# A change to a kernel

A Trainium2 kernel in raw Bass. Each change is traced through the code before it is run; then its result is given, and at the end why.

## The inputs

From the reference program:

~~~python
D_MODEL = 1024
BATCH = 1
SEQ = 256
DEPTH = 2
N_EVEN = (DEPTH + 1) // 2
N_ODD = DEPTH // 2
D_A = D_MODEL // 2
D_B = D_MODEL // 2
CONV_A = 31
CONV_B = 3
D_IN_EVEN = 2 * D_A + 3 * D_B
D_RNN = D_MODEL
RNN_BLOCK = 256
RNN_HEADS = D_RNN // RNN_BLOCK
CONV_C = 4
LRU_C = 8.0
N_EXPERTS = 16
N_EXPERT_GROUPS = 4
EXPERTS_PER_GROUP = N_EXPERTS // N_EXPERT_GROUPS
TOP_K = 2
D_EXPERT = D_MODEL
MOE_BLOCK = 128
LN_EPS = 1e-5
ALPHA = (2.0 * DEPTH) ** 0.25
BETA = (8.0 * DEPTH) ** -0.25
HEAD_DIM = 64
A_HEADS = 4
IDX_HEADS = 8
IDX_DIM = 64
DSA_TOPK_MAX = 256
DSA_IDX_SCALE = (IDX_HEADS ** -0.5) * (IDX_DIM ** -0.5)
B_HEADS = 4
MOBA_BLOCK = 256
MOBA_TOPK = 3
MOBA_Q_CHUNK = 64
C_HEADS = 8
Q_BLOCK = 128
D_FF = 2816
ROPE_THETA = 10000.0
RMS_EPS = 1e-6
A_WIDTH = A_HEADS * HEAD_DIM
B_WIDTH = B_HEADS * HEAD_DIM
C_WIDTH = C_HEADS * HEAD_DIM
MIX_WIDTH = A_WIDTH + B_WIDTH + C_WIDTH
IN_WIDTH = sum(IN_SIZES)
_drawn_inputs = setup_inputs
def setup_inputs(seed=0):
    out = dict(first_inputs(seed))
    for name, value in second_inputs(seed + 1).items():
        if name != "x":
            out[name + "_2"] = value
    return out
def setup_inputs(seed=0):
    import zlib
    import numpy as np
    out = dict(_drawn_inputs(seed))
    spreads = {}
    factors = {'even_a_ln_g': 2.682,
     'even_a_ln_b': 2.754,
     'odd_b_gate_a': 7.209,
     'odd_b_gate_x': 6.414,
     'a_q_norm_2': 6.952,
     'a_k_norm_2': 7.623,
     'b_q_norm_2': 7.714,
     'b_k_norm_2': 7.604,
     'c_q_norm_2': 6.119,
     'c_k_norm_2': 6.311}
    for name, (base, spread) in spreads.items():
        noise = np.random.default_rng([zlib.crc32(name.encode()), seed]).standard_normal(out[name].shape)
        drawn = base * np.exp(spread * noise) if base else spread * noise
        out[name] = __import__('jax').numpy.asarray(drawn.astype(out[name].dtype))
    for name, factor in factors.items():
        out[name] = (out[name] * factor).astype(out[name].dtype)
    return out
~~~

## The kernel

This version passes the check below. Parts that the changes do not touch are left out, as marked.

~~~python
from contextlib import ExitStack
import concourse.bass as bass
from concourse import mybir
ALU = mybir.AluOpType
ACT = mybir.ActivationFunctionType
AX = mybir.AxisListType.X
F32 = mybir.dt.float32
F32R = mybir.dt.float32r
I32 = mybir.dt.int32
P = 128
SEQ = 256
TB = SEQ // P
D = 1024
KC = D // P
SLOT = 2048
RAW_SLOTS = 6
SPLIT_SLOTS = 3
AHEAD = 3
DEPTH = 2
# ... lines 20 to 29 left out
NE = 16
NG = 4
EPG = NE // NG
CAP = 64
ROUNDS = SEQ // CAP
MOE_CHUNKS = 12
D_FF = 2816
FF_COLS = 256
FF_GROUPS = D_FF // FF_COLS
# ... lines 39 to 57 left out
C_ODD_IN = C_MOE0 + NE * MOE_CHUNKS
C_GATES = C_ODD_IN + 2 * (2 * D // 512)
# ... lines 60 to 80 left out
class N:
    def __init__(self, base, *terms):
        self.base, self.terms = base, terms
    def __add__(self, n):
        return N(self.base + n, *self.terms)
    def __sub__(self, n):
        return self + (-n)
    def times(self, m):
        return N(self.base * m, *[(r, k * m) for r, k in self.terms])
    def plus(self, reg, k):
        return N(self.base, *self.terms, (reg, k))
    @property
    def v(self):
        out = self.base
        for r, k in self.terms:
            out = r * k + out
        return out
# ... lines 98 to 103 left out
def build_program(nc, A, out, stop=99):
    ctx = ExitStack()
    with ctx:
        base = (nc.sbuf_base + 63) // 64 * 64
        place = [base]
        def at(name, shape, dt=F32):
            cols = 1
            for s in shape[1:]:
                cols *= s
            t = nc.alloc_sbuf_tensor_at(name, shape, dt, offset=place[0])
            place[0] += (cols * 4 + 31) // 32 * 32
            assert place[0] <= nc.sbuf_usable_end, name
            return t
        def sem(name):
            return ctx.enter_context(nc.semaphore(name))
# ... lines 119 to 124 left out
        ident = at("ident", [P, P])
        tri = at("tri", [P, 2 * P])
        tri_strict = at("tri_strict", [P, P])
        slot_ids = at("slot_ids", [P, ROUNDS, P])
# ... lines 129 to 143 left out
        std = at("std", [P, TB])
        rstd = at("rstd", [P, TB])
        nmr = at("nmr", [P, TB])
        sp8 = at("sp8", [P, 8])
        spt = at("spt", [P, 4, 8])
        head_gain = at("head_gain", [P, 6, HD])
        fb = at("fb", [P, C_HEADS])
        region = place[0]
        lng = at("lng", [P, D])
        lnb = at("lnb", [P, D])
        region1 = place[0]
        vrows = [at(f"vrows{i}", [P, P]) for i in range(len(VEC_SETS))]
        place[0] = region1
        u_even = at("u_even", [P, TB, EVEN_IN])
# ... lines 158 to 175 left out
        X_hi = at("X_hi", [P, TB, D], F32R)
        X_lo = at("X_lo", [P, TB, D], F32R)
        xe = at("xe", [P, KC, 2 * CAP], F32R)
        pick = at("pick", [P, TB, P], F32R)
        pickT = at("pickT", [P, SEQ], F32R)
        gslot = at("gslot", [P, 1])
        gb = at("gb", [CAP, 2, 512])
        ub = at("ub", [CAP, 2, 512])
        heT = at("heT", [P, KC, 2 * CAP], F32R)
        Y_hi = at("Y_hi", [P, D], F32R)
        Y_lo = at("Y_lo", [P, D], F32R)
# ... lines 187 to 191 left out
        rank = at("rank", [P, TB, NE])
        top2 = at("top2", [P, TB, NE])
        gscore = at("gscore", [P, TB, NG])
        grank = at("grank", [P, TB, NG])
        gcmp = at("gcmp", [P, TB, NG, NG])
        gcmp2 = at("gcmp2", [P, TB, NG, NG])
        chosen = at("chosen", [P, TB, NE])
        pos = at("pos", [P, TB, NE + 1])
        gate = at("gate", [P, TB, NE])
        count_max = at("count_max", [P, 1])
        count_i = at("count_i", [P, 1], I32)
        ov_raw = at("ov_raw", [P, D])
        ov_hi = at("ov_hi", [P, D], F32R)
        ov_lo = at("ov_lo", [P, D], F32R)
        place[0] = region
        xn = at("xn", [P, TB, D])
        sg = at("sg", [P, 2, 512])
        hb = at("hb", [P, 512])
# ... lines 210 to 215 left out
        QK = at("QK", [P, TB, 2560])
# ... lines 217 to 239 left out
        acc = ctx.enter_context(nc.psum_tensor("acc", [P, 4, 512], F32))
        W = ctx.enter_context(nc.psum_tensor("W", [P, 4, 512], F32))
        landed = [sem(f"landed{i}") for i in range(RAW_SLOTS)]
        hi_ready = sem("hi_ready")
        lo_ready = sem("lo_ready")
        used = sem("used")
        small_in = sem("small_in")
        consts = sem("consts")
        vec_ps = sem("vec_ps")
        vecs_ok = sem("vecs_ok")
        wr_ok = sem("wr_ok")
        xt_ps, xt_hi_s, xt_lo_s = sem("xt_ps"), sem("xt_hi_s"), sem("xt_lo_s")
        tm_act, tm_dve = sem("tm_act"), sem("tm_dve")
        ln_in = sem("ln_in")
        ln_mv, ln_std, ln_rs = sem("ln_mv"), sem("ln_std"), sem("ln_rs")
        ln_x1a, ln_x0, ln_x1 = sem("ln_x1a"), sem("ln_x0"), sem("ln_x1")
        x_ready = sem("x_ready")
        ev = {n: sem("ev_" + n) for n in ("pad", "sig", "a", "bx", "tp", "tr", "conv", "back", "mv", "std", "an", "an_ps", "silu", "done")}
        od = {n: sem("od_" + n) for n in ("pad", "tp", "tr", "xc", "hi", "lo", "gates", "ri", "nla", "exp", "m2", "sqrt", "h", "out_hi", "done", "sp", "sp2")}
        rt = {n: sem("rt_" + n) for n in ("xhi", "xlo", "logits", "max", "exp", "chosen", "ranks", "counts", "ready")}
        me = {n: sem("me_" + n) for n in ("pick", "ga", "xe", "pt", "pte", "gb", "g", "sg", "ub", "h", "tr", "hh", "hT", "yh", "y", "sc")}
        rm = {n: sem("rm_" + n) for n in ("ssa", "ssd", "std", "rs", "xa", "xd")}
# ... lines 262 to 268 stand in the diff
            return c.base % RAW_SLOTS
        def split_slot(c):
# ... lines 271 to 276 stand in the diff
            w = heads * HD
            src = proj[:, :, src_at:src_at + w].rearrange("p b (h d) -> p b h d", d=HD)
            dst = QK[:, :, dst_at:dst_at + w].rearrange("p b (h d) -> p b h d", d=HD)
            tmp = scratch[:, :, 0:w].rearrange("p b (h d) -> p b h d", d=HD)
            for b in range(TB):
                eng.tensor_tensor(dst[:, b], src[:, b], ropeC[:, b:b + 1, :].to_broadcast([P, heads, HD]), ALU.mult)
                for lo, hi in ((0, 32), (32, 0)):
# ... lines 284 to 292 stand in the diff
                if c.terms or c.base >= RAW_SLOTS:
                    sp.wait_ge(lo_ready, (c - (RAW_SLOTS - 1)).v)
                k, n = shape
                dst = raw[slot_of(c)][:, 0:k * n].rearrange("p (k n) -> p k n", k=k)
# ... lines 297 to 304 stand in the diff
                for k in range(KC):
                    load(c0 + k, rows(w, k * P, 1, 0, D), (1, D))
            def moe(layer, c0):
                with sp.Fori(0, NE) as e:
                    w1 = A["moe_w1"][layer, bass.ds(e, 1)].rearrange("a k n -> (a k) n")
                    w3 = A["moe_w3"][layer, bass.ds(e, 1)].rearrange("a k n -> (a k) n")
                    w2 = A["moe_w2"][layer, bass.ds(e, 1)].rearrange("a k n -> (a k) n")
                    c = N(c0).plus(e, MOE_CHUNKS)
                    i = 0
                    for n in range(2):
                        for w in (w1, w3):
                            for half in range(2):
                                load(c + i, rows(w, 512 * half, 4, 512 * n, 512), (4, 512))
                                i += 1
# ... lines 319 to 324 stand in the diff
                wd = A[f"ffn{which}_w_down_2"][bass.ds(l, 1)].rearrange("a k n -> (a k) n")
                def up(w, c, j):
                    src = w[:, bass.ds(j * FF_COLS, FF_COLS)].rearrange("(k p) n -> p k n", p=P)
                    load(c, src, (KC, FF_COLS))
                def down(c, j):
                    src = wd[bass.ds(j * FF_COLS, FF_COLS), :].rearrange("(k p) n -> p k n", p=P)
# ... lines 331 to 337 stand in the diff
                        up(wu, c + 1, i * 2 + (t + 1))
                        down(c + 2, i * 2 + t)
                down(c0 + (FF_CHUNKS - 1), FF_GROUPS - 1)
            projection(N(C_EVEN_IN), A["even_w_in"][0], EVEN_IN // 512, 512)
            out_projection(N(C_EVEN_OUT), A["even_w_out"][0])
# ... lines 343 to 349 stand in the diff
                out_projection(N(C_ODD_OUT), A["odd_w_out"][0])
            if stop >= 3:
                moe(1, C_MOE1)
            if stop >= 4:
                with sp.Fori(0, DEPTH) as l:
                    c0 = N(C_LAYERS).plus(l, LAYER_CHUNKS)
                    ffn(c0 + C_FFN1, l, 1)
                    w_in = A["w_in_2"][bass.ds(l, 1)].rearrange("a k n -> (a k) n")
                    w_out = A["w_out_2"][bass.ds(l, 1)].rearrange("a k n -> (a k) n")
                    projection(c0 + C_MIX_IN, w_in, IN_GROUPS, IN_COLS)
                    out_projection(c0 + C_MIX_OUT, w_out)
                    ffn(c0 + C_FFN2, l, 2)
                sp.wait_ge(x_ready, X_LAYERS + 3 * DEPTH)
            if stop < 4:
# ... lines 364 to 369 stand in the diff
        @block.gpsimd
        def _(pool):
            g = nc.gpsimd
            pool.dma_start(x[:], A["x"].rearrange("a (b p) d -> p (a b) d", p=P)).then_inc(small_in, 16)
            for i, names in enumerate(VEC_SETS):
                r = 0
                for name, n in names:
                    a = A[name]
                    dims = "abcd"[:len(a.shape)]
                    flat = a.rearrange(f"{' '.join(dims)} -> ({' '.join(dims)})")
# ... lines 380 to 382 left out
            pool.dma_start(wr[:], A["w_router"].rearrange("(k p) e -> p k e", p=P)).then_inc(small_in, 16)
            pool.dma_start(br[:], A["b_router"].partition_broadcast(P)).then_inc(small_in, 16)
            pool.dma_start(ropeC[:], A["rope_cos"].rearrange("(b p) d -> p b d", p=P)).then_inc(small_in, 16)
            pool.dma_start(ropeS[:], A["rope_sin"].rearrange("(b p) d -> p b d", p=P)).then_inc(small_in, 16)
            def load_ln(i):
                which, layer = 1 + i % 2, i // 2
                pool.dma_start(lng[:], A[f"ln{which}_g"][layer].partition_broadcast(P)).then_inc(ln_in, 16)
                pool.dma_start(lnb[:], A[f"ln{which}_b"][layer].partition_broadcast(P)).then_inc(ln_in, 16)
# ... lines 391 to 440 left out
        def _(act):
            s = nc.scalar
            def split(c, cols=SLOT):
                act.wait_ge(landed[slot_of(c)], landed_count(c).v)
                if c.terms or c.base >= SPLIT_SLOTS:
                    act.wait_ge(used, (c - (SPLIT_SLOTS - 1)).v)
                s.activation(w_hi[split_slot(c)][:, 0:cols], raw[slot_of(c)][:, 0:cols], ACT.Copy).then_inc(hi_ready, 1)
            def transposed(call, gain=None):
                for q in range(4):
                    act.wait_ge(xt_ps, (call.times(4) + (q + 1)).v)
                    if gain is None:
                        last = s.activation(xT_hi[:, 2 * q:2 * q + 2, :].rearrange("p a t -> p (a t)"), W[:, q, :], ACT.Copy)
                    else:
                        for kk in range(2):
                            last = s.activation(xT_hi[:, 2 * q + kk, :], W[:, q, kk * SEQ:(kk + 1) * SEQ], ACT.Copy,
                                                scale=gain(2 * q + kk))
                    last.then_inc(xt_hi_s, 1)
            def projection(c0, dst, groups, n):
                for j in range(groups):
                    split(c0 + (2 * j + AHEAD), n_after(c0 + (2 * j + AHEAD)))
                    act.wait_ge(used, (c0 + (2 * j + 2)).v)
                    s.activation(dst[:, 0, n * j:n * (j + 1)], W[:, (2 * j) % 4, 0:n], ACT.Copy).then_inc(tm_act, 1)
                    split(c0 + (2 * j + 1 + AHEAD), n_after(c0 + (2 * j + 1 + AHEAD)))
# ... lines 464 to 470 left out
            def layer_norm(i):
# ... lines 472 to 474 left out
                s.activation(x[:, 1, :], x[:, 1, :], ACT.Identity, bias=nmr[:, 1:2], scale=rstd[:, 1:2]).then_inc(ln_x1a, 1)
# ... lines 476 to 506 left out
            s.activation(xT_hi[:, 0:4, :], a2[:], ACT.Copy).then_inc(ev["silu"], 1)
# ... lines 508 to 516 left out
            def experts(layer, c0):
                i = layer
                transposed(N(1 + 2 * layer))
                s.activation(X_hi[:], x[:], ACT.Copy).then_inc(rt["xhi"], 1)
                act.wait_ge(rt["max"], i + 1)
                s.activation(prob[:], prob[:], ACT.Exp).then_inc(rt["exp"], 1)
                for half in range(2):
                    act.wait_ge(me["ga"], 34 * layer + half + 1)
                    s.activation(xe[:, 4 * half:4 * half + 4, :], W[:, 3, :], ACT.Copy).then_inc(me["xe"], 1)
                with act.Fori(0, NE) as e:
# ... lines 527 to 529 left out
                    def bottom(dst, bank, n, after, name):
                        act.wait_ge(used, (c + after).v)
                        s.activation(dst[:, n, :], W[CAP:P, bank, :], ACT.Copy).then_inc(me[name], 1)
                    def silu(n):
                        act.wait_ge(me["g"], (two + (n + 1)).v)
                        s.activation(gb[:, n, :], gb[:, n, :], ACT.Silu).then_inc(me["sg"], 1)
                    def hidden_hi(n):
                        act.wait_ge(me["tr"], (two + (n + 1)).v)
                        s.activation(heT[:, 4 * n:4 * n + 4, 0:CAP],
                                     W[:, 3, 256 * n:256 * n + 256].rearrange("p (k t) -> p k t", t=CAP),
                                     ACT.Copy).then_inc(me["hh"], 1)
# ... lines 541 to 545 left out
                    s.activation(gslot[:], W[:, 3, SEQ:SEQ + 1], ACT.Copy).then_inc(me["pte"], 1)
# ... lines 547 to 560 left out
                    hidden_hi(1)
                    split(c + 13)
                    for half in range(2):
                        act.wait_ge(me["ga"], (N(34 * layer + half + 3).plus(e, 2)).v)
                        s.activation(xe[:, 4 * half:4 * half + 4, :], W[:, 3, :], ACT.Copy).then_inc(me["xe"], 1)
                        if half == 0:
                            split(c + 14)
# ... lines 568 to 573 stand in the diff
            if stop >= 2:
                transposed(N(2))
                projection(N(C_ODD_IN), u_odd, 2 * D // 512, 512)
                act.wait_ge(od["pad"], 1)
                for i in range(8):
# ... lines 579 to 584 left out
                act.wait_ge(od["sp"], 1)
# ... lines 586 to 589 left out
                s.activation(xT_hi[:], xc[:], ACT.Copy).then_inc(od["hi"], 1)
# ... lines 591 to 602 left out
                s.activation(xT_hi[:], xc[:], ACT.Copy).then_inc(od["out_hi"], 1)
# ... lines 604 to 608 left out
            def rms(call):
# ... lines 610 to 613 left out
                s.activation(std[:], std[:], ACT.Sqrt, bias=rmeps[:], scale=1.0 / D).then_inc(rm["std"], 1)
                act.wait_ge(rm["rs"], (call + 1).v)
                s.activation(xn[:, 0, :], x[:, 0, :], ACT.Copy, scale=rstd[:, 0:1]).then_inc(rm["xa"], 1)
# ... lines 617 to 619 left out
            def ffn(c0, last):
                def silu(parity, consumed):
                    act.wait_ge(used, consumed.v)
                    s.activation(sg[:, parity, :], W[:, 2 * parity, :], ACT.Silu).then_inc(ff["sg"], 1)
# ... lines 624 to 642 left out
            def mixer(l, c0):
                lay = N(0, (l, 1))
                c = c0 + C_MIX_IN
                for j in range(IN_GROUPS):
                    split(c + (2 * j + 3), 4 * IN_COLS if 2 * j + 3 < 16 else D)
                    act.wait_ge(used, (c + (2 * j + 2)).v)
                    s.activation(proj[:, 0, IN_COLS * j:IN_COLS * (j + 1)], W[:, (2 * j) % 4, 0:IN_COLS],
                                 ACT.Copy).then_inc(tm_act, 1)
# ... lines 651 to 660 left out
                s.activation(hrs[:], hsum[:], ACT.Sqrt, bias=rmeps[:], scale=1.0 / HD).then_inc(mx["std"], 1)
# ... lines 662 to 668 left out
                s.activation(QK[:, :, 960:1024], QK[:, :, 896:960], ACT.Copy).then_inc(mx["dup"], 1)
                for i in range(0, 10, 2):
                    act.wait_ge(mx["qkt"], (lay.times(10) + (i + 1)).v)
# ... lines 672 to 709 left out
        def _(dve):
# ... lines 711 to 720 left out
            def transposed(call, gain=None):
                for q in range(4):
                    dve.wait_ge(xt_hi_s, (call.times(4) + (q + 1)).v)
                    hi = xT_hi[:, 2 * q:2 * q + 2, :].rearrange("p a t -> p (a t)").bitcast(F32)
                    lo = xT_lo[:, 2 * q:2 * q + 2, :].rearrange("p a t -> p (a t)")
                    if gain is None:
                        last = v.tensor_tensor(lo, W[:, q, :], hi, ALU.subtract)
                    else:
                        for kk in range(2):
                            cols = slice(kk * SEQ, (kk + 1) * SEQ)
# ... lines 731 to 733 left out
            def projection(c0, dst, groups, n):
                for j in range(groups):
                    rest(c0 + (2 * j + AHEAD), n_after(c0 + (2 * j + AHEAD)))
                    dve.wait_ge(used, (c0 + (2 * j + 2)).v)
                    v.tensor_copy(dst[:, 1, n * j:n * (j + 1)], W[:, (2 * j + 1) % 4, 0:n]).then_inc(tm_dve, 1)
                    rest(c0 + (2 * j + 1 + AHEAD), n_after(c0 + (2 * j + 1 + AHEAD)))
# ... lines 740 to 829 left out
            v.tensor_tensor(xT_lo[:, 0:4, :], a2[:], xT_hi[:, 0:4, :].bitcast(F32), ALU.subtract).then_inc(ev["done"], 1)
# ... lines 831 to 844 left out
            def experts(layer, c0):
                i = layer
                transposed(N(1 + 2 * layer))
                dve.wait_ge(rt["xhi"], i + 1)
                v.tensor_tensor(X_lo[:], x[:], X_hi[:].bitcast(F32), ALU.subtract).then_inc(rt["xlo"], 1)
                dve.wait_ge(rt["logits"], i + 1)
# ... lines 851 to 857 left out
                v.drain().then_inc(rt["max"], 1)
                dve.wait_ge(rt["exp"], i + 1)
# ... lines 860 to 878 left out
                v.drain().then_inc(rt["chosen"], 1)
# ... lines 880 to 886 left out
                dve.wait_ge(rt["ranks"], i + 1)
# ... lines 888 to 894 left out
                v.drain().then_inc(rt["ready"], 1)
                def pick_tokens(e):
                    for b in range(TB):
                        last = v.tensor_scalar(pick[:, b, :], slot_ids[:, 0, :], pos[:, b, e], None, ALU.is_equal)
                    last.then_inc(me["pick"], 1)
                pick_tokens(slice(0, 1))
                with dve.Fori(0, NE) as e:
# ... lines 902 to 907 left out
                    def hidden(bank, n):
# ... lines 909 to 911 left out
                        v.tensor_tensor(ub[:, n, :], ub[:, n, :], gb[:, n, :], ALU.mult).then_inc(me["h"], 1)
                    def hidden_lo(n):
                        dve.wait_ge(me["hh"], (two + (n + 1)).v)
                        v.tensor_tensor(heT[:, 4 * n:4 * n + 4, CAP:2 * CAP],
                                        W[:, 3, 256 * n:256 * n + 256].rearrange("p (k t) -> p k t", t=CAP),
                                        heT[:, 4 * n:4 * n + 4, 0:CAP].bitcast(F32), ALU.subtract).then_inc(me["hT"], 1)
                    rest(c + 3)
                    rest(c + 4)
                    add_bottom(gb, 0, 0, "gb").then_inc(me["g"], 1)
# ... lines 921 to 925 left out
                    add_bottom(gb, 2, 1, "gb").then_inc(me["g"], 1)
# ... lines 927 to 931 left out
                    pick_tokens(bass.ds(e + 1, 1))
                    rest(c + 11)
                    rest(c + 12)
                    hidden_lo(1)
                    rest(c + 13)
                    rest(c + 14)
# ... lines 938 to 943 stand in the diff
            if stop >= 2:
                v.memset(xrT[:, :, 0:CONV_C - 1], 0.0).then_inc(od["pad"], 1)
                v.scalar_tensor_tensor(spt[:, 0, :], vecs[:, VEC_AT["odd_lam"]:VEC_AT["odd_lam"] + 8], -1.0,
                                       vecs[:, VEC_AT["odd_lam"]:VEC_AT["odd_lam"] + 8], ALU.mult, ALU.max).then_inc(od["sp"], 1)
                transposed(N(2))
                projection(N(C_ODD_IN), u_odd, 2 * D // 512, 512)
# ... lines 950 to 959 left out
                dve.sem_inc(od["xc"], 1)
# ... lines 961 to 977 left out
                dve.wait_ge(od["hi"], 1)
                v.tensor_tensor(xT_lo[:], xc[:], xT_hi[:].bitcast(F32), ALU.subtract).then_inc(od["lo"], 1)
# ... lines 980 to 989 left out
                v.scalar_tensor_tensor(lru_t[:].rearrange("p a t -> p (a t)"), xc[:].rearrange("p a t -> p (a t)"), 1.0,
                                       lru_t[:].rearrange("p a t -> p (a t)"), ALU.add, ALU.mult).then_inc(od["m2"], 1)
# ... lines 992 to 999 left out
                dve.wait_ge(od["out_hi"], 1)
                v.tensor_tensor(xT_lo[:], xc[:], xT_hi[:].bitcast(F32), ALU.subtract).then_inc(od["done"], 1)
# ... lines 1002 to 1023 left out
            def ffn(c0, sg0, last):
                def hidden(parity, consumed, n):
# ... lines 1026 to 1029 left out
                    hi, lo = (t[:, parity].rearrange("p a t -> p (a t)") for t in (hT_hi, hT_lo))
# ... lines 1031 to 1054 left out
            def mixer(l, c0):
# ... lines 1056 to 1127 left out
                def finish(u):
# ... lines 1129 to 1136 left out
                    if grp >= 2:
                        v.drain()
                        flat = attn[:, b, 256 * grp:256 * (grp + 1)]
# ... lines 1140 to 1178 left out
        def _(pe):
# ... lines 1180 to 1189 left out
            def wait_xT(call):
                pe.wait_ge(xt_lo_s, (call + 1).times(4).v)
# ... lines 1192 to 1195 left out
            def projection(c0, groups, n, before):
                for j in range(groups):
                    for half in range(2):
                        c = c0 + (2 * j + half)
                        pe.wait_ge(lo_ready, (c + 1).v)
                        if half == 0 and j >= 2:
                            pe.wait_ge(tm_act, (before + (j - 1)).v)
                            pe.wait_ge(tm_dve, (before + (j - 1)).v)
                        hi, lo = w_hi[split_slot(c)], w_lo[split_slot(c)]
                        for k in range(4):
                            kc = 4 * half + k
                            for b in range(TB):
                                tok = slice(b * P, (b + 1) * P)
                                last = exact(W[:, (2 * j + b) % 4, 0:n], xT_hi[:, kc, tok], xT_lo[:, kc, tok],
                                             hi[:, k * n:(k + 1) * n], lo[:, k * n:(k + 1) * n], kc == 0, kc == KC - 1)
                        last.then_inc(used, 1)
            def into_acc(c, kn, a_hi, a_lo, first, final):
                pe.wait_ge(lo_ready, (c + 1).v)
                hi, lo = w_hi[split_slot(c)], w_lo[split_slot(c)]
                for k in range(kn):
                    for b in range(TB):
                        tok = slice(b * P, (b + 1) * P)
                        st, sp_ = first and k == 0, final and k == kn - 1
                        for n in range(2):
                            cols = slice(k * D + 512 * n, k * D + 512 * (n + 1))
                            t.matmul(acc[:, 2 * b + n, :], a_hi(k)[:, tok], hi[:, cols], start=st, stop=False)
                            t.matmul(acc[:, 2 * b + n, :], a_hi(k)[:, tok], lo[:, cols], start=False, stop=False)
                        for n in range(2):
                            cols = slice(k * D + 512 * n, k * D + 512 * (n + 1))
# ... lines 1225 to 1261 left out
            for i in range(2):
                for kk in range(2):
                    c = 2 * i + kk
                    for b in range(TB):
                        last = t.transpose(W[:, 2 + i, kk * SEQ + b * P:kk * SEQ + (b + 1) * P], an[:, b, c * P:(c + 1) * P], ident[:])
# ... lines 1267 to 1272 stand in the diff
                wait_xT(N(1 + 2 * layer))
                pe.wait_ge(wr_ok, 1)
                for b in range(TB):
                    tok = slice(b * P, (b + 1) * P)
                    for k in range(KC):
                        last = exact(W[:, 0, b * NE:(b + 1) * NE], xT_hi[:, k, tok], xT_lo[:, k, tok],
                                     wr_hi[:, k, :], wr_lo[:, k, :], k == 0, k == KC - 1)
                last.then_inc(rt["logits"], 1)
                pe.wait_ge(rt["xhi"], i + 1)
                for n in range(4):
                    t.matmul(acc[:, n, :], zeros[:], X_hi[:, 0, 0:512], start=True, stop=False, skip_group_check=True)
                pe.wait_ge(rt["chosen"], i + 1)
                ones = tri[:, P:2 * P]
                t.matmul(W[:, 1, 0:NE], tri_strict[:], top2[:, 0, :], start=True, stop=True)
                t.matmul(W[:, 1, NE:2 * NE], ones, top2[:, 0, :], start=True, stop=False)
# ... lines 1288 to 1307 stand in the diff
                    two = one.times(2)
                    xes = N(34 * layer).plus(e, 2)
                    def chunk(c, bank, first):
                        pe.wait_ge(lo_ready, (c + 1).v)
                        for k in range(4):
                            kc = k + (0 if first else 4)
                            cols = slice(512 * k, 512 * (k + 1))
# ... lines 1315 to 1317 left out
                    def turn_hidden(n):
                        pe.wait_ge(me["h"], (two + (n + 1)).v)
                        for k in range(4):
                            turn = t.matmul if k == 0 else t.transpose
# ... lines 1322 to 1324 left out
                    def down(c, i):
                        pe.wait_ge(lo_ready, (c + 1).v)
                        for k in range(2):
                            kc = 2 * i + k
                            for w in (w_hi, w_lo):
                                for n in range(2):
                                    cols = slice(k * D + 512 * n, k * D + 512 * (n + 1))
                                    last = t.matmul(W[:, 1 + n, :], heT[:, kc, :], w[split_slot(c)][:, cols],
                                                    start=(kc == 0 and w is w_hi), stop=(kc == KC - 1 and w is w_lo))
                        last.then_inc(used, 1)
                    pe.wait_ge(me["xe"], (xes + 2).v)
                    chunk(c, 0, True)
                    chunk(c + 1, 0, False)
                    for b in range(TB):
                        t.transpose(W[:, 3, b * P:(b + 1) * P], pick[:, b, :].bitcast(F32), ident[:])
# ... lines 1340 to 1347 stand in the diff
                    chunk(c + 5, 2, False)
                    pe.wait_ge(me["pte"], (one + 1).v)
                    turn_hidden(0)
                    chunk(c + 6, 0, True)
                    chunk(c + 7, 0, False)
                    pe.wait_ge(me["hT"], (two + 1).v)
                    pe.wait_ge(me["g"], (two + 2).v)
                    down(c + 8, 0)
                    down(c + 9, 1)
                    turn_hidden(1)
# ... lines 1358 to 1374 stand in the diff
                transposes(N(2), x, ((x_ready, 3),))
                wait_xT(N(2))
                projection(N(C_ODD_IN), 2 * D // 512, 512, N(5))
                pe.wait_ge(tm_act, 9)
# ... lines 1379 to 1388 left out
                ga, gx = N(C_GATES), N(C_GATES + 1)
                pe.wait_ge(lo_ready, C_GATES + 2)
                pe.wait_ge(od["tr"], 8)
                pe.wait_ge(od["lo"], 1)
                for h in range(RNN_HEADS):
                    for jc in range(2):
# ... lines 1395 to 1397 left out
                        for part, c in enumerate((ga, gx)):
                            for ic in range(2):
                                cols = slice((2 * h + ic) * 256 + jc * P, (2 * h + ic) * 256 + (jc + 1) * P)
# ... lines 1401 to 1404 left out
                pe.wait_ge(od["done"], 1)
# ... lines 1406 to 1408 left out
            def ffn(c0, h0):
                def up(c, bank):
                    pe.wait_ge(lo_ready, (c + 1).v)
                    hi, lo = w_hi[split_slot(c)], w_lo[split_slot(c)]
                    for f in range(2):
                        for kc in range(KC):
                            cols = slice(kc * FF_COLS + f * P, kc * FF_COLS + (f + 1) * P)
                            last = exact_w(W[:, bank, f * SEQ:(f + 1) * SEQ], hi[:, cols], lo[:, cols], kc)
                    last.then_inc(used, 1)
# ... lines 1418 to 1421 left out
                def down(c, parity, n, first, final):
                    pe.wait_ge(ff["hT"], n.v)
                    into_acc(c, 2, lambda k: hT_hi[:, parity, k, :], lambda k: hT_lo[:, parity, k, :], first, final)
                up(c0, 0)
                up(c0 + 1, 1)
                first = True
# ... lines 1428 to 1438 left out
            def mixer(l, c0):
# ... lines 1440 to 1442 left out
                for i in range(10):
                    if i >= 4:
                        pe.wait_ge(mx["qkta" if i % 2 == 0 else "qktd"], (lay.times(5) + ((i - 4) // 2 + 1)).v)
# ... lines 1446 to 1450 left out
                pe.wait_ge(mx["qkta"], (lay + 1).times(5).v)
                pe.wait_ge(mx["qktd"], (lay + 1).times(5).v)
# ... lines 1453 to 1462 left out
                pe.wait_ge(mx["relu"], (lay + 1).times(2).v)
                pe.wait_ge(mx["nlf"], (lay + 1).v)
                def scores(u):
                    b, grp = u // 4, u % 4
                    if u >= 2:
                        pe.wait_ge(mx["sb"], (lay.times(8) + (u - 1)).v)
# ... lines 1469 to 1521 left out
def kernel(**inputs):
# ... lines 1523 to 1527 left out
    arrays, A = {}, {}
    for name, a in {**inputs, "rope_cos": cos, "rope_sin": sin}.items():
        a = np.ascontiguousarray(a)
        arrays[f"in_{name}"] = a
        A[name] = nc.dram_tensor(f"in_{name}", a.shape, mybir.dt.from_np(a.dtype), kind="ExternalInput").ap()
# ... lines 1533 to 1536 left out
~~~

## The check

Each version is built for the chip and then run in the instruction-level simulator with its race detector on. The run must end, and the outputs must be finite and agree with the reference within bounds. A version can fail by a data race, a semaphore race, a deadlock, NaN or inf, wrong values, a read of memory that it has not written, or a refusal by the build. The simulator fills memory that was never written with NaN and refuses most reads of bytes that still belong to an earlier tile.

## Change 1, to the kernel above

~~~diff
--- before.py
+++ after.py
@@ -262,7 +262,7 @@
         ff = {n: sem("ff_" + n) for n in ("sg", "h", "hT")}
         mx = {n: sem("mx_" + n) for n in ("in", "sq", "ss", "std", "ng", "qkp", "qkd", "dup", "qkt", "qkta", "qktd", "is", "relu",
                                           "bias", "z", "e", "ln", "nlf", "s", "sb", "p", "t", "te", "o", "at", "x", "cg", "ib")}
-        ov = {n: sem("ov_" + n) for n in ()}
+        ov = [{n: sem(f"ov{i}_" + n) for n in ("landed", "hi", "lo", "free", "tensor", "scalar", "vector")} for i in range(DEPTH)]
         stored = sem("stored")
         block = ctx.enter_context(nc.Block())
         def slot_of(c):
@@ -271,6 +271,16 @@
             return c.base % SPLIT_SLOTS
         def landed_count(c):
             return N(16 * (c.base // RAW_SLOTS + 1), *[(r, 16 * (k // RAW_SLOTS)) for r, k in c.terms])
+        OV_STEPS = {"tensor": ("gathered0", "gathered1", "turned", "hidden_turned", "added"),
+                    "scalar": ("tokens0", "tokens1", "choice", "lower_halves", "gated", "hidden_hi", "out_hi"),
+                    "vector": ("pick", "gate_sum", "hidden", "hidden_lo", "out_lo")}
+        def ov_done(o, step, k):
+            engine = next(n for n, steps in OV_STEPS.items() if step in steps)
+            steps = OV_STEPS[engine]
+            return o[engine], (k.times(len(steps)) + (steps.index(step) + 1)).v
+        def crowded(eng, layer, later=0):
+            eng.wait_ge(rt["ready"], layer + 1)
+            return eng.If(eng.value_load(count_i[0:1, 0:1], min_val=0, max_val=SEQ) > later * SEQ + CAP)
         def vec(name, i):
             return vecs[:, VEC_AT[name] + i:VEC_AT[name] + i + 1]
         def rotate(eng, src_at, dst_at, heads, scratch):
@@ -284,9 +294,8 @@
                     sin = ropeS[:, b:b + 1, lo:lo + 32].to_broadcast([P, heads, 32])
                     eng.tensor_tensor(tmp[:, b, :, lo:lo + 32], src[:, b, :, hi:hi + 32], sin, ALU.mult)
             eng.drain()
-            eng.tensor_tensor(dst_flat(dst_at, w), dst_flat(dst_at, w), scratch[:, :, 0:w], ALU.add)
-        def dst_flat(at0, w):
-            return QK[:, :, at0:at0 + w]
+            flat = QK[:, :, dst_at:dst_at + w]
+            eng.tensor_tensor(flat, flat, scratch[:, :, 0:w], ALU.add)
         @block.sync
         def _(sp):
             def load(c, src, shape):
@@ -297,8 +306,8 @@
                 sp.dma_start(dst, src).then_inc(landed[slot_of(c)], 16)
             def rows(w, r0, k, c0, n):
                 return w[r0:r0 + k * P, c0:c0 + n].rearrange("(k p) n -> p k n", p=P)
-            def projection(c0, w, groups, n):
-                for j in range(groups):
+            def projection(c0, w, groups, n, first=0):
+                for j in range(first, groups):
                     for half in range(2):
                         load(c0 + (2 * j + half), rows(w, 512 * half, 4, n * j, n), (4, n))
             def out_projection(c0, w):
@@ -319,6 +328,16 @@
                     for k in range(4):
                         load(c + i, rows(w2, 256 * k, 2, 0, D), (2, D))
                         i += 1
+            def more_rounds(layer, crowd):
+                o = ov[layer]
+                with crowd:
+                    with sp.Fori(0, ROUNDS - 1) as r:
+                        with sp.Fori(0, NE) as e:
+                            for i, name in enumerate(("moe_w1", "moe_w3", "moe_w2")):
+                                w = A[name][layer, bass.ds(e, 1)].rearrange("a k n -> (a k) n")
+                                for kc in range(KC):
+                                    sp.wait_ge(o["free"], N(KC * i + kc + 1, (r, 24 * NE), (e, 24)).v)
+                                    sp.dma_start(ov_raw[:], w[kc * P:(kc + 1) * P, :]).then_inc(o["landed"], 16)
             def ffn(c0, l, which):
                 wg = A[f"ffn{which}_w_gate_2"][bass.ds(l, 1)].rearrange("a k n -> (a k) n")
                 wu = A[f"ffn{which}_w_up_2"][bass.ds(l, 1)].rearrange("a k n -> (a k) n")
@@ -331,7 +350,14 @@
                     load(c, src, (2, D))
                 up(wg, c0, 0)
                 up(wu, c0 + 1, 0)
-                with sp.Fori(0, (FF_GROUPS - 1) // 2) as i:
+                for j in range(2):
+                    c = c0 + (2 + 3 * j)
+                    up(wg, c, j + 1)
+                    up(wu, c + 1, j + 1)
+                    down(c + 2, j)
+                    if j == 0 and which == 1:
+                        more_rounds(1, crowded(sp, 1, l))
+                with sp.Fori(1, (FF_GROUPS - 1) // 2) as i:
                     for t in range(2):
                         c = (c0 + (2 + 3 * t)).plus(i, 6)
                         up(wg, c, i * 2 + (t + 1))
@@ -343,7 +369,9 @@
             if stop >= 1:
                 moe(0, C_MOE0)
             if stop >= 2:
-                projection(N(C_ODD_IN), A["odd_w_in"][0], 2 * D // 512, 512)
+                projection(N(C_ODD_IN), A["odd_w_in"][0], 3, 512)
+                more_rounds(0, crowded(sp, 0))
+                projection(N(C_ODD_IN), A["odd_w_in"][0], 2 * D // 512, 512, 3)
                 for i, name in enumerate(("odd_w_gate_a", "odd_w_gate_x")):
                     src = A[name].rearrange("a h (c p) j -> p (a h c) j", p=P)
                     load(N(C_GATES + i), src, (8, 256))
@@ -364,6 +392,7 @@
                 if stop % 2:
                     for k in range(3):
                         load(N((C_MOE0, C_ODD_IN, C_MOE1, C_LAYERS)[stop] + k), A["moe_w2"][0, 0][0:256].rearrange("(k p) n -> p k n", p=P), (2, D))
+                    more_rounds(stop // 2, crowded(sp, stop // 2))
                 sp.wait_ge(x_ready, stop + 2)
             sp.dma_start(out.rearrange("a (b p) d -> p (a b) d", p=P), x[:]).then_inc(stored, 16)
             sp.wait_ge(stored, 16)
@@ -568,6 +597,36 @@
                     act.wait_ge(used, (c + MOE_CHUNKS).v)
                     act.wait_ge(me["pte"], (one + 1).v)
                     s.activation(Y_hi[:], W[:, 1:3, :].rearrange("p a n -> p (a n)"), ACT.Copy, scale=gslot[:]).then_inc(me["yh"], 1)
+                with crowded(act, layer):
+                    more_rounds(layer)
+            def more_rounds(layer):
+                o = ov[layer]
+                with act.Fori(0, ROUNDS - 1) as r:
+                    with act.Fori(0, NE) as e:
+                        k = N(0, (r, NE), (e, 1))
+                        def split_rows(i):
+                            c = k.times(24) + i
+                            act.wait_ge(o["landed"], (c + 1).times(16).v)
+                            s.activation(ov_hi[:], ov_raw[:], ACT.Copy).then_inc(o["hi"], 1)
+                        for half in range(2):
+                            act.wait_ge(*ov_done(o, f"gathered{half}", k))
+                            s.activation(xe[:, 4 * half:4 * half + 4, :], W[:, 3, :], ACT.Copy).then_inc(o["scalar"], 1)
+                        act.wait_ge(*ov_done(o, "turned", k))
+                        s.activation(pickT[:], W[:, 0, 0:SEQ], ACT.Copy)
+                        s.activation(gslot[:], W[:, 0, SEQ:SEQ + 1], ACT.Copy).then_inc(o["scalar"], 1)
+                        for i in range(2 * KC):
+                            split_rows(i)
+                        act.wait_ge(o["free"], (k.times(24) + (2 * KC + 1)).v)
+                        s.activation(gb[:], W[CAP:P, 0:2, :], ACT.Copy)
+                        s.activation(ub[:], W[CAP:P, 2:4, :], ACT.Copy).then_inc(o["scalar"], 1)
+                        act.wait_ge(*ov_done(o, "gate_sum", k))
+                        s.activation(gb[:], gb[:], ACT.Silu).then_inc(o["scalar"], 1)
+                        act.wait_ge(*ov_done(o, "hidden_turned", k))
+                        s.activation(heT[:, :, 0:CAP], W[:, 0, :].rearrange("p (k t) -> p k t", t=CAP), ACT.Copy).then_inc(o["scalar"], 1)
+                        for i in range(2 * KC, 3 * KC):
+                            split_rows(i)
+                        act.wait_ge(o["free"], (k.times(24) + (3 * KC + 1)).v)
+                        s.activation(Y_hi[:], W[:, 1:3, :].rearrange("p a n -> p (a n)"), ACT.Copy, scale=gslot[:]).then_inc(o["scalar"], 1)
             if stop >= 1:
                 experts(0, C_MOE0)
                 layer_norm(1)
@@ -938,6 +997,39 @@
                     dve.wait_ge(me["yh"], (one + 1).v)
                     v.scalar_tensor_tensor(Y_lo[:], W[:, 1:3, :].rearrange("p a n -> p (a n)"), gslot[:, 0:1],
                                            Y_hi[:].bitcast(F32), ALU.mult, ALU.subtract).then_inc(me["y"], 1)
+                with crowded(dve, layer):
+                    more_rounds(layer)
+            def more_rounds(layer):
+                o = ov[layer]
+                dve.wait_ge(me["ga"], 34 * (layer + 1))
+                with dve.Fori(0, ROUNDS - 1) as r:
+                    with dve.Fori(0, NE) as e:
+                        k = N(0, (r, NE), (e, 1))
+                        def rest_rows(i):
+                            dve.wait_ge(o["hi"], (k.times(24) + (i + 1)).v)
+                            v.tensor_tensor(ov_lo[:], ov_raw[:], ov_hi[:].bitcast(F32), ALU.subtract).then_inc(o["lo"], 1)
+                        v.drain()
+                        for b in range(TB):
+                            last = v.tensor_scalar(pick[:, b, :], slot_ids[:, bass.ds(r + 1, 1), :].rearrange("p a s -> p (a s)"),
+                                                   pos[:, b, bass.ds(e, 1)], None, ALU.is_equal)
+                        last.then_inc(o["vector"], 1)
+                        for i in range(2 * KC):
+                            rest_rows(i)
+                        dve.wait_ge(*ov_done(o, "lower_halves", k))
+                        v.tensor_tensor(gb[:], W[0:CAP, 0:2, :], gb[:], ALU.add).then_inc(o["vector"], 1)
+                        v.tensor_tensor(ub[:], W[0:CAP, 2:4, :], ub[:], ALU.add)
+                        v.drain()
+                        dve.wait_ge(*ov_done(o, "gated", k))
+                        v.tensor_tensor(ub[:], ub[:], gb[:], ALU.mult).then_inc(o["vector"], 1)
+                        dve.wait_ge(*ov_done(o, "hidden_hi", k))
+                        v.tensor_tensor(heT[:, :, CAP:2 * CAP], W[:, 0, :].rearrange("p (k t) -> p k t", t=CAP),
+                                        heT[:, :, 0:CAP].bitcast(F32), ALU.subtract).then_inc(o["vector"], 1)
+                        for i in range(2 * KC, 3 * KC):
+                            rest_rows(i)
+                        dve.wait_ge(*ov_done(o, "out_hi", k))
+                        v.scalar_tensor_tensor(Y_lo[:], W[:, 1:3, :].rearrange("p a n -> p (a n)"), gslot[:, 0:1],
+                                               Y_hi[:].bitcast(F32), ALU.mult, ALU.subtract).then_inc(o["vector"], 1)
+                        dve.wait_ge(*ov_done(o, "added", k))
             if stop >= 1:
                 experts(0, C_MOE0)
                 layer_norm(1, me["sc"], NE)
@@ -1267,6 +1359,21 @@
                 last.then_inc(ev["an_ps"], 1)
             pe.wait_ge(ev["done"], 1)
             out_projection(N(C_EVEN_OUT))
+            def gather(half, done):
+                for k in range(4):
+                    for part, X in enumerate((X_hi, X_lo)):
+                        for b in range(TB):
+                            kc = 4 * half + k
+                            last = t.matmul(W[:, 3, k * P + part * CAP:k * P + (part + 1) * CAP], X[:, b, kc * P:(kc + 1) * P],
+                                            pick[:, b, 0:CAP], start=(b == 0), stop=(b == TB - 1))
+                last.then_inc(done, 1)
+            def scatter(done):
+                for b in range(TB):
+                    for Y in (Y_hi, Y_lo):
+                        for n in range(2):
+                            last = t.matmul(acc[:, 2 * b + n, :], pickT[:, b * P:(b + 1) * P], Y[:, 512 * n:512 * (n + 1)],
+                                            start=False, stop=False, skip_group_check=True)
+                last.then_inc(done, 1)
             def experts(layer, c0):
                 i = layer
                 transposes(N(1 + 2 * layer), x, ((x_ready, 2 + 2 * layer),))
@@ -1288,20 +1395,12 @@
                 t.matmul(W[:, 1, NE:2 * NE], tri_strict[:], top2[:, 1, :], start=False, stop=True)
                 t.matmul(W[:, 1, 2 * NE:3 * NE], ones, top2[:, 0, :], start=True, stop=False)
                 t.matmul(W[:, 1, 2 * NE:3 * NE], ones, top2[:, 1, :], start=False, stop=True).then_inc(rt["ranks"], 1)
-                def gather(half):
-                    for k in range(4):
-                        for part, X in enumerate((X_hi, X_lo)):
-                            for b in range(TB):
-                                kc = 4 * half + k
-                                last = t.matmul(W[:, 3, k * P + part * CAP:k * P + (part + 1) * CAP], X[:, b, kc * P:(kc + 1) * P],
-                                                pick[:, b, 0:CAP], start=(b == 0), stop=(b == TB - 1))
-                    last.then_inc(me["ga"], 1)
                 pe.wait_ge(rt["xlo"], i + 1)
                 pe.wait_ge(me["pick"], 17 * layer + 1)
                 for half in range(2):
                     if half:
                         pe.wait_ge(me["xe"], 34 * layer + 1)
-                    gather(half)
+                    gather(half, me["ga"])
                 with pe.Fori(0, NE) as e:
                     c = N(c0).plus(e, MOE_CHUNKS)
                     one = N(NE * layer).plus(e, 1)
@@ -1340,8 +1439,6 @@
                     for b in range(TB):
                         last = t.matmul(W[:, 3, SEQ:SEQ + 1], pick[:, b, :].bitcast(F32), gate[:, b, bass.ds(e, 1)], start=(b == 0), stop=(b == TB - 1))
                     last.then_inc(me["pt"], 1)
-                    if True:
-                        pe.wait_ge(me["pick"], N(17 * layer + 1).plus(e, 1).v)
                     chunk(c + 2, 1, True)
                     chunk(c + 3, 1, False)
                     chunk(c + 4, 2, True)
@@ -1358,17 +1455,59 @@
                     pe.wait_ge(me["hT"], (two + 2).v)
                     down(c + 10, 2)
                     pe.wait_ge(me["pick"], N(17 * layer + 2).plus(e, 1).v)
-                    gather(0)
+                    gather(0, me["ga"])
                     down(c + 11, 3)
                     pe.wait_ge(me["xe"], (xes + 3).v)
-                    gather(1)
+                    gather(1, me["ga"])
                     pe.wait_ge(me["y"], (one + 1).v)
-                    for b in range(TB):
-                        for Y in (Y_hi, Y_lo):
+                    scatter(me["sc"])
+                pe.wait_ge(me["xe"], 34 * (layer + 1))
+                with crowded(pe, layer):
+                    more_rounds(layer)
+            def more_rounds(layer):
+                o = ov[layer]
+                pe.sem_inc(o["free"], 1)
+                with pe.Fori(0, ROUNDS - 1) as r:
+                    with pe.Fori(0, NE) as e:
+                        k = N(0, (r, NE), (e, 1))
+                        pe.wait_ge(*ov_done(o, "pick", k))
+                        for half in range(2):
+                            if half:
+                                pe.wait_ge(*ov_done(o, "tokens0", k))
+                            gather(half, o["tensor"])
+                        for b in range(TB):
+                            t.transpose(W[:, 0, b * P:(b + 1) * P], pick[:, b, :].bitcast(F32), ident[:])
+                        for b in range(TB):
+                            last = t.matmul(W[:, 0, SEQ:SEQ + 1], pick[:, b, :].bitcast(F32), gate[:, b, bass.ds(e, 1)],
+                                            start=(b == 0), stop=(b == TB - 1))
+                        last.then_inc(o["tensor"], 1)
+                        pe.wait_ge(*ov_done(o, "tokens1", k))
+                        pe.wait_ge(*ov_done(o, "choice", k))
+                        for i in range(2 * KC):
+                            pe.wait_ge(o["lo"], (k.times(24) + (i + 1)).v)
+                            kc = i % KC
                             for n in range(2):
-                                last = t.matmul(acc[:, 2 * b + n, :], pickT[:, b * P:(b + 1) * P].bitcast(F32R) if False else pickT[:, b * P:(b + 1) * P],
-                                                Y[:, 512 * n:512 * (n + 1)], start=False, stop=False, skip_group_check=True)
-                    last.then_inc(me["sc"], 1)
+                                cols = slice(512 * n, 512 * (n + 1))
+                                out = W[:, 2 * (i // KC) + n, :]
+                                t.matmul(out, xe[:, kc, :], ov_hi[:, cols], start=(kc == 0), stop=False)
+                                last = t.matmul(out, xe[:, kc, :], ov_lo[:, cols], start=False, stop=(kc == KC - 1))
+                            last.then_inc(o["free"], 1)
+                        pe.wait_ge(*ov_done(o, "hidden", k))
+                        for kc in range(KC):
+                            turn = t.matmul if kc == 0 else t.transpose
+                            last = turn(W[:, 0, kc * CAP:(kc + 1) * CAP], ub[:, kc // 4, (kc % 4) * P:(kc % 4 + 1) * P],
+                                        ident[0:CAP, 0:CAP], **({"start": True, "stop": True} if kc == 0 else {}))
+                        last.then_inc(o["tensor"], 1)
+                        pe.wait_ge(*ov_done(o, "hidden_lo", k))
+                        for kc in range(KC):
+                            pe.wait_ge(o["lo"], (k.times(24) + (2 * KC + kc + 1)).v)
+                            for n in range(2):
+                                cols = slice(512 * n, 512 * (n + 1))
+                                t.matmul(W[:, 1 + n, :], heT[:, kc, :], ov_hi[:, cols], start=(kc == 0), stop=False)
+                                last = t.matmul(W[:, 1 + n, :], heT[:, kc, :], ov_lo[:, cols], start=False, stop=(kc == KC - 1))
+                            last.then_inc(o["free"], 1)
+                        pe.wait_ge(*ov_done(o, "out_lo", k))
+                        scatter(o["tensor"])
             if stop >= 1:
                 experts(0, C_MOE0)
             if stop >= 2:
~~~

### Trace

1. The hunks, in order.
- `ov` goes from an empty dict to two dicts of seven semaphores, one per layer.
- `OV_STEPS`, `ov_done` and `crowded` are added. `crowded` waits `rt["ready"]`, loads `count_i[0:1, 0:1]` and opens an `If`.
- `dst_flat` is inlined as `flat`.
- Sync `projection` gets `first`; a sync `more_rounds` loads `ov_raw`, waiting `free` and incrementing `landed`.
- Sync `ffn` peels the first trip and puts `more_rounds(1, crowded(sp, 1, l))` inside the `l` loop. The odd projection is cut at group 3. The `stop` branch gets a call.
- ScalarE `more_rounds`: xe, pickT, gslot, ov_hi, gb, ub, heT, Y_hi, W banks 0 to 3.
- VectorE `more_rounds`: pick, ov_lo, gb, ub, heT, Y_lo.
- TensorE: `gather` and `scatter` are hoisted, one `me["pick"]` wait goes, and a `more_rounds` on W and acc is added.

2. Semaphores. Printed ones before: 6 landed, 21 single ones through `x_ready`, ev 14, od 17, rt 9, me 16, rm 6, ff 3, mx 28, stored 1, which is 121. Adding 14 gives 135, under the 256 that the Trainium skill's overview states.

3. The inlined `flat` is the same slice `QK[:, :, dst_at:dst_at + w]`. Closed.

4. Peeled `ffn`. Old trip i=0: t=0 gives chunks c0+2, +3, +4 with columns j=1 and down 0; t=1 gives c0+5, +6, +7. New: j=0 and j=1 give the same. `Fori(1, 5)` at i=1 starts at c0+8; at i=4, t=1 it is c0+29..31, then the last down. Sequence unchanged.

5. Removed wait: `me["pick"] >= 17*layer+1+e`. At e=0 the prologue waits `17 * layer + 1`. At e=7 it would be 17L+8, and trip 6 already waited 17L+2+6. Redundant on the same engine. Closed.

6. Step counts. `tensor`: gather, gather, gate matmul, turn, scatter, 5 increments against 5 names. `scalar`: two xe copies, gslot, ub, silu, heT, Y_hi, 7 against 7. `vector`: pick, gb add, mult, heT low, Y_lo, 5 against 5. The issue orders match the tuples. At k=0, 20 and 47 "added" is 5, 105 and 240.

7. `free`. `pe.sem_inc` makes 1. Load m waits m+1. At k=0 chunk 0 waits 1, and PE raises it to 2 after chunk 0. After 16 chunks it is 17, which ScalarE waits as `2 * KC + 1`. After 24 it is 25, its `3 * KC + 1`. The last load, m=1151, waits 1152. One DMA is in flight at a time, so `landed` in steps of 16 is unambiguous.

8. Does one ov_raw/ov_hi/ov_lo set race? Load m needs chunk m-1 finished by PE, which waited `lo`, which waited `hi`. ScalarE rewrites ov_hi only after `landed`, hence after `free`. Closed by `sp.wait_ge(o["free"], ...)`.

9. Banks inside a round. Bank 3: gather 1 waits tokens0, and up-projection waits tokens1. Bank 0: transposes, then "choice", then up. ScalarE reads rows 64..127 after free 17; VectorE reads after lower_halves; PE re-enters bank 0 after "hidden". Banks 1 and 2 get down sums, read by ScalarE then VectorE, and PE waits out_lo. The next round starts behind "added", then "pick". No cycle and no overlap. The start on the gate matmul clears bits, not the transposed data, per the Trainium skill's PSUM page.

10. Same-engine reads. VectorE's ub add precedes the mult with `v.drain()` and a wait between. gslot is used as ScalarE scale after a `free` wait that depends on "choice". pick is rewritten after `me["ga"] >= 34*(layer+1)`: 2 + 2*16 = 34 per layer. Closed.

11. Engines that skip the rounds. The preceding version processes only CAP=64 slots per expert and passes, which suggests counts of at most 64. Then PE, ScalarE and VectorE do not enter, and `free` stays 0. Sync must take the same decision every time it evaluates `crowded`.

12. Sync, layer 0. Six odd chunks are loaded before the read. Chunk C_ODD_IN+5 needs lo_ready at C_ODD_IN, and the expert loop splits through c+14, three past its end. No deadlock. The read has no order against the odd phase's first writes; whether those touch count_i's bytes depends on left-out placements.

13. Sync, layer 1. The call stands in `Fori(0, DEPTH) as l`, so `count_i` is loaded twice. At l=0 the threshold is 64. At l=1 it is 256+64=320, which no true count exceeds. Does count_i still hold a count at l=1?

14. Placement. `count_i` belongs to the expert layout, and `place[0] = region` then restarts for xn, sg, hb, QK and the mixer's buffers. If the expert layout starts at region1, which is region+8192 after lng and lnb, printed sizes up to Y_lo are: X_hi and X_lo 16384, xe 4096, pick and pickT 2048, gslot 32, gb and ub 8192, heT 4096, Y 8192, sum 43040. Then rank, top2, gscore, grank, gcmp, gcmp2, chosen, pos, gate, count_max give 128+128+32+32+128+... about 1 KiB. So count_i is near region+52 KiB, plus left-out lines.

15. The later layout: xn 8192, sg 4096, hb 2048 make 14336, then six left-out lines, QK at 20480 bytes, and 23 more left-out lines. hT_hi/hT_lo and proj must also fit. proj has IN_GROUPS groups, eight by `2 * j + 3 < 16`; with 474 columns each over two blocks it is about 30 KiB. xn, sg, hb, proj and QK alone reach about 64 KiB if placed apart. The exact addresses are left out, but an overlap with count_i is likely.

16. Ordering of that second read. At l=1 sync passes load c0+4 only after lo_ready reaches c0-1, so the mixer of l=0 has already written. The read would be ordered and would return float bits. A positive normal float read as int32 is far above 320, and sync would enter `more_rounds(1, ...)` and wait `o["free"] >= 1`, which PE never raises when uncrowded. A negative float would skip the branch, if the bounds given to `value_load` are not enforced.

17. Weighing. The rounds themselves are consistent. The riskiest access is sync's `count_i` load at l=1, whose bytes come from a region restarted for the layers. If they are overwritten with a positive float, sync never loads the second layer's chunk c0+5 and everything stalls. If left-out placements spare the bytes, nothing printed fails. The stall is possible rather than certain, and ranks first. The layer-0 read against odd-phase writes ranks second.

Verdict before the run: it deadlocks (chance of passing: 46 in 100).

### Result

The version read memory that it had not written, or went out of bounds.

~~~text
RuntimeError: Attempt to read data for sbuf tensor count_i_137 (id: 94) accessed memory that's potentially conflicting with
  - attn_158 (line 113, 
~~~

## Trying a fix

Step 17, resting on steps 13 and 14, found it: the refused `count_i_137` read is very likely sync's at `l=1`, through `crowded(sp, 1, l)`, after `attn_158` took those bytes. The message is cut after line 113, `at`'s allocation. `count_i` needs bytes outside the reused region.

~~~diff
--- before.py
+++ after.py
@@ -149,4 +149,5 @@
         head_gain = at("head_gain", [P, 6, HD])
         fb = at("fb", [P, C_HEADS])
+        count_i = at("count_i", [P, 1], I32)
         region = place[0]
         lng = at("lng", [P, D])
@@ -200,5 +201,4 @@
         gate = at("gate", [P, TB, NE])
         count_max = at("count_max", [P, 1])
-        count_i = at("count_i", [P, 1], I32)
         ov_raw = at("ov_raw", [P, D])
         ov_hi = at("ov_hi", [P, D], F32R)
~~~

Before `region`, `count_i` keeps layer 1's count, so `l=1` compares at most 256 with 320 and skips; the layer-0 read escapes the odd buffers too. VectorE's layer-1 write follows the layer-0 reads through later chunks and projections. The expert layout keeps its total, while the others end 32 bytes higher, which could trip the `at` assertion if one was full. A hidden fault inside the rounds would show only with a count above 64, so passing is likely. Chance of passing: 85 in 100.

The patched version passed the check.

The pass bears out that `count_i` needed bytes that nothing else rewrites before its last read; the patched version was not run on a chip. The patch cures the fault and gives up no overlap and no part of the change, only 32 bytes in the other layouts. The run does not single out the `l=1` trip, nor show that the rounds were entered. "VectorE's layer-1 write" rests on left-out lines.

## Why change 1 failed

The check's rule decides: it refuses most reads of bytes that belong to another tile, and this one at the load itself, before the comparison with the threshold can make the value harmless. Before the change no printed sync line read `count_i`, so the restarted layouts could take its bytes.

A chip has no such refusal and would read attention data (not run). By the code, a word above 320 sends sync into the branch. Uncrowded, it waits on `free` for ever; crowded, `free` is already high and its DMAs write `ov_raw` over reused bytes. A word at or below 320 does no harm, if the load's bounds are not enforced.

The trace in hindsight. Steps 13 to 16 reached the cause, and step 17 ranked the right access first but gave it the wrong outcome: "If they are overwritten with a positive float, sync never loads the second layer's chunk c0+5 and everything stalls."

It rested on a false claim in step 16, that the read "would return float bits": both steps assumed that the simulator would hand back the overwritten word and branch on it. The check as stated "refuses most reads of bytes that still belong to an earlier tile", and it refused this one. `eng.value_load(...)` runs before the comparison, so once another tensor has written over `count_i`'s bytes the run stops at the load, whatever the sign of the word. The forecast should have been the memory read.

Step 12 left a second suspicion, the layer-0 read against odd-phase writes. The patched version does not have it, since `count_i` then shares no bytes with any later layout. The recounted sums in steps 2 and 7 hold, and so does the 43040 of step 14. Under that step's assumed start, its printed sizes put `count_i` at region+52256 bytes before the left-out lines are added, which is 51 KiB and not 52, and this changes nothing.

To carry over. When a change adds a later read of a tensor, check whether another tensor placed over its bytes is written before that read, and in a loop check this on every trip. Rank the checker's refusal of the read itself above anything the stale value would cause.
